# A change to a kernel

A Trainium2 kernel in raw Bass. Each change is traced through the code before it is run; then its result is given, and at the end why.

## The inputs

From the reference program:

~~~python
D_MODEL = 1024
BATCH = 1
SEQ = 256
DEPTH = 2
CONV_WIDTH = D_MODEL // 2
CONV_HEAD_DIM = 64
N_CONV_HEADS = CONV_WIDTH // CONV_HEAD_DIM
CONV_K = 3
SSM_WIDTH = D_MODEL - CONV_WIDTH
SSM_GROUP = 16
SSM_GROUPS = SSM_WIDTH // SSM_GROUP
SSM_STATE = 64
MIX_WIDTH = CONV_WIDTH + SSM_WIDTH
IN_COLS = 3 * CONV_WIDTH + SSM_WIDTH
D_FF = ((8 * D_MODEL // 3 + 127) // 128) * 128
PLE_DIM = 256
EPS = 1e-6
DT_MIN = 1e-3
DT_MAX = 1e-1
kernel_name = "hymba_style_conv_s5_macaron_trunk"
~~~

The reference program's inputs, by name, type and shape:

~~~text
x: float32 [1, 256, 1024]
p: float32 [2, 1, 256, 256]
ffn1_norm: float32 [2, 1024]
ffn1_w_gate: float32 [2, 1024, 2816]
ffn1_w_up: float32 [2, 1024, 2816]
ffn1_w_down: float32 [2, 2816, 1024]
mix_norm: float32 [2, 1024]
w_in: float32 [2, 1024, 2048]
conv_w: float32 [2, 3, 512]
conv_b: float32 [2, 512]
ssm_A_re: float32 [2, 32, 64]
ssm_A_im: float32 [2, 32, 64]
ssm_B_re: float32 [2, 32, 64, 16]
ssm_B_im: float32 [2, 32, 64, 16]
ssm_C_re: float32 [2, 32, 16, 64]
ssm_C_im: float32 [2, 32, 16, 64]
ssm_D: float32 [2, 32, 16]
ssm_log_dt: float32 [2, 32]
glu_w: float32 [2, 512, 512]
glu_b: float32 [2, 512]
conv_out_norm: float32 [2, 512]
ssm_out_norm: float32 [2, 512]
w_out: float32 [2, 1024, 1024]
ffn2_norm: float32 [2, 1024]
ffn2_w_gate: float32 [2, 1024, 2816]
ffn2_w_up: float32 [2, 1024, 2816]
ffn2_w_down: float32 [2, 2816, 1024]
ple_norm: float32 [2, 1024]
ple_w_gate: float32 [2, 1024, 1024]
ple_w_proj: float32 [2, 256, 1024]
final_norm: float32 [1024]
~~~

## The kernel

This version passes the check below. Parts that the changes do not touch are left out, as marked.

~~~python
import math
from contextlib import ExitStack
import concourse.bass as bass
from concourse import mybir
F32 = mybir.dt.float32
F32R = mybir.dt.float32r
I32 = mybir.dt.int32
ALU = mybir.AluOpType
ACT = mybir.ActivationFunctionType
P = 128
D = 1024
SEQ = 256
DEPTH = 2
# ... lines 14 to 16 left out
NCH = CW // P
# ... lines 18 to 23 left out
SLOTS = 3
# ... lines 25 to 36 left out
U_PROJ = U_FFN2 + 3 * NFC
U_GATE = U_PROJ + 1
# ... lines 39 to 41 left out
V_NORM = [0, 8, 16, 24]
V_CW, V_CB, V_GB, V_GA, V_GS = 32, 44, 48, 52, 56
# ... lines 44 to 57 left out
ACC = (2, 3, 4, 5)
# ... lines 59 to 67 left out
def trunk(nc, x, p, ffn1_norm, ffn1_w_gate, ffn1_w_up, ffn1_w_down, mix_norm, w_in, conv_w, conv_b,
# ... lines 69 to 71 left out
    with ExitStack() as ctx:
        def sb(name, shape, dt=F32):
            return ctx.enter_context(nc.sbuf_tensor(name, shape, dt))
        def sem(name):
            return ctx.enter_context(nc.semaphore(name))
        ps = ctx.enter_context(nc.psum_tensor("ps", [P, 8, 512], F32))
        raw = sb("raw", [P, SLOTS, UNIT])
        wH = sb("wH", [P, SLOTS, UNIT], F32R)
        wL = sb("wL", [P, SLOTS, UNIT], F32R)
# ... lines 81 to 87 stand in the diff
        pTH = sb("pTH", [P, 2, SEQ], F32R)
        pTL = sb("pTL", [P, 2, SEQ], F32R)
        pvec = sb("pvec", [P, P])
        pvT = sb("pvT", [P, DEPTH, P])
# ... lines 92 to 109 left out
        hidb = bufB[:, 512:1024].rearrange("p (t k c) -> p t k c", t=NT, k=2)
        hTb = hTf[:].rearrange("p k (t n) -> p t k n", t=NT)
        u4 = bufB[:, :].rearrange("p (b c) -> p b c", b=NB)
        bufA = sb("bufA", [P, 2048])
# ... lines 114 to 120 stand in the diff
        cy = bufA[:, 1024:2048].rearrange("p (i n) -> p i n", i=NCH)
        vv = sb("vv", [P, NCH, SEQ + 2])
        ctmp = sb("ctmp", [P, SEQ])
        pvec0 = ctmp[:, 0:P]
# ... lines 125 to 161 left out
        ld = [sem(f"ld{s}") for s in range(SLOTS)]
        first_ld, second_ld, b_ld = sem("first_ld"), sem("second_ld"), sem("b_ld")
        quarter_ld, x_half_ld = sem("quarter_ld"), sem("x_half_ld")
        wl_quarter = sem("wl_quarter")
        wh_done, wl_half, wl_done, wt_used = sem("wh_done"), sem("wl_half"), sem("wl_done"), sem("wt_used")
        x_ld = [sem(f"x_ld{t}") for t in range(NT)]
        vec0_ld, vec_ld, bc_ld, fin_ld, stored = (sem(n) for n in ("vec0_ld", "vec_ld", "bc_ld", "fin_ld", "stored"))
        consts = sem("consts")
# ... lines 170 to 176 stand in the diff
        ct_ps, ct_done, pt_ps, pth_done = sem("ct_ps"), sem("ct_done"), sem("pt_ps"), sem("pth_done")
        ptl_done, hgb_done = sem("ptl_done"), sem("hgb_done")
        ssm_ready, et_ps, et_done = sem("ssm_ready"), sem("et_ps"), sem("et_done")
        etd_done, eti_done = sem("etd_done"), sem("eti_done")
        kt_ps, kt_done = sem("kt_ps"), sem("kt_done")
        kc_ps, kc_done, kc_full, taps_done = sem("kc_ps"), sem("kc_done"), sem("kc_full"), sem("taps_done")
        rsx_done, ems_done, z_out, u4a_done, u4d_done = (
            sem("rsx_done"), sem("ems_done"), sem("z_out"), sem("u4a_done"), sem("u4d_done"))
        du_ps, dle_done = sem("du_ps"), sem("dle_done")
        diag_done, rsb_ps, rsb_done, us_done = sem("diag_done"), sem("rsb_ps"), sem("rsb_done"), sem("us_done")
        c_out, cv_done = sem("c_out"), sem("cv_done")
        dl_ps, rot_in, scan_done, rot_out, s_done, y_ps = (
            sem("dl_ps"), sem("rot_in"), sem("scan_done"), sem("rot_out"), sem("s_done"), sem("y_ps"))
        convd_done, sq_done, sqs_done, st_ps, msy_done, rsy_done = (
            sem("convd_done"), sem("sq_done"), sem("sqs_done"), sem("st_ps"), sem("msy_done"),
            sem("rsy_done"))
        yh_done, yl_done, xa_done = sem("yh_done"), sem("yl_done"), sem("xa_done")
        ysq_done, cub_done, tanh_done, zg_done = sem("ysq_done"), sem("cub_done"), sem("tanh_done"), sem("zg_done")
        zt_ps, ze_done, zgh_done, zgl_done, s0_done = (
            sem("zt_ps"), sem("ze_done"), sem("zgh_done"), sem("zgl_done"), sem("s0_done"))
        glu_h0, th2_done, yy_done = sem("glu_h0"), sem("th2_done"), sem("yy_done")
        pp_done, gate_done, gx_done = sem("pp_done"), sem("gate_done"), sem("gx_done")
        pool_link, dve_link, fin_done, passed = sem("pool_link"), sem("dve_link"), sem("fin_done"), sem("passed")
        fin_x, fin_ms, fin_act, last_half = sem("fin_x"), sem("fin_ms"), sem("fin_act"), sem("last_half")
        PER_SLOT = UNITS // SLOTS
# ... lines 202 to 207 stand in the diff
            return l * sum(UA) + sum(UA[:h + 1])
        def placed_dve(l, h):
            return 32 * l + 16 * (h + 1) - placed_act(l, h)
        def y_at(k, i):
# ... lines 212 to 215 left out
        def vectors(engine, l, part=slice(None)):
            rows = [(V_NORM[0], ffn1_norm), (V_NORM[1], mix_norm), (V_NORM[2], ffn2_norm), (V_NORM[3], ple_norm),
# ... lines 218 to 233 left out
        def _(sp):
# ... lines 235 to 291 left out
            def at(w, l):
# ... lines 293 to 303 left out
            def next_vectors(l):
                sp.wait_ge(pvt_done, l)
# ... lines 306 to 329 left out
            sp.wait_ge(x_ready, DEPTH * 16 + 12)
# ... lines 331 to 336 left out
        def _(act):
            nc.scalar.preload_act_table_set("silu_and_others")
            def split(l, n, slot, load, between=None):
# ... lines 340 to 345 left out
                for a in range(2):
                    if a == 1 and between:
                        between()
                    if a == 1 and halves:
                        act.wait_ge(ld[slot], 32)
                    w = slice(a * UNIT // 2, (a + 1) * UNIT // 2)
                    nc.scalar.activation(wH[:, slot, w], raw[:, slot, w], ACT.Copy).then_inc(wh_done, 1)
            def split_at(l, n, between=None):
                split(l, n, n % SLOTS, n // SLOTS + 1, between)
            def squares(l, m, t):
# ... lines 356 to 358 left out
                if m == 0:
                    nc.scalar.activation(vv[:, :, 2:SEQ + 2], xres[:, t, :].rearrange("p (i n) -> p i n", i=NCH), ACT.Square,
                                         accum_out=ssq[:, t:t + 1]).then_inc(ssq_done, 1)
                    return
                nc.scalar.activation(bufB[:, :], xres[:, t, :], ACT.Square,
# ... lines 364 to 378 stand in the diff
                norm_H(l, m, 1)
                squares(l, m, 0)
                squares(l, m, 1)
                norm_H(l, m, 2)
                norm_H(l, m, 3)
                split_at(l, second)
            def mixer_norm(l):
# ... lines 386 to 390 left out
                for g in range(2):
                    nc.scalar.activation(kcf.rearrange("p (x g c) -> p g x c", g=2, c=GRP)[:, g],
                                         ps[:, g, 0:256].rearrange("p (x c) -> p x c", c=GRP), ACT.Copy).then_inc(kt_done, 1)
# ... lines 394 to 398 left out
                nc.scalar.activation(kcf, ps[:, 0, :], ACT.Copy).then_inc(kc_done, 1)
                E_turned(l, 0, 2)
                def diagonals():
                    for t in range(NT):
                        act.wait_ge(rsx_done, l * 2 + (t + 1))
                        nc.scalar.activation(diag[:, t, :], ident[:], ACT.Copy, scale=rs[:, t:t + 1]).then_inc(diag_done, 1)
                split_at(l, U_IN + 2, diagonals)
                act.wait_ge(rsb_ps, l + 1)
                nc.scalar.activation(rsb[:], ps[:, 4, 0:SEQ], ACT.Copy).then_inc(rsb_done, 1)
                if l not in EI_EARLY:
                    E_turned(l, 1, 0)
            def E_turned(l, r, b):
# ... lines 411 to 413 left out
                nc.scalar.activation((ETr, ETi)[r][:, 4 * b:4 * b + 4, :],
                                     ps[:, E_BANKS[r][b], :].rearrange("p (b c) -> p b c", b=4),
                                     ACT.Copy).then_inc(et_done, 1)
            def silus(l, f, i, unit_b, between=None):
                for t in range(NT):
# ... lines 419 to 424 left out
                    nc.scalar.activation(sil[:, t, :], ps[:, t, 0:FC], ACT.Silu,
                                         scale=rs[:, t:t + 1]).then_inc(sil_done, 1)
            def hidden_H(l, f, i):
# ... lines 428 to 430 left out
                nc.scalar.activation(hTH[:], hTf[:], ACT.Copy).then_inc(hh_done, 1)
            def last_hidden_H(l, f):
                act.wait_ge(ht_turned, l * (2 * NFC) + (f + 1) * NFC)
                for t in range(NT):
# ... lines 435 to 439 left out
                    nc.scalar.activation(hTH[:, :, t * P:(t + 1) * P],
                                         ps[:, 6, :].rearrange("p (k n) -> p k n", k=2)[:, :, t * P:(t + 1) * P],
                                         ACT.Copy).then_inc(hh_done, 1)
            def vectors_turned(l, first):
                act.wait_ge(pvt_ps, l + 1)
                nc.scalar.activation(pvT[:, l, first:P], ps[:, 7, first:P], ACT.Copy).then_inc(pvt_done, 1)
            def c_turned(l, r):
                act.wait_ge(ct_ps, l * 2 + (r + 1))
                for g in range(2):
                    src = ps[64 * g:64 * g + 64, TURNED[r], :].rearrange("p (b g h) -> p b g h", b=NB, g=2)
                    nc.scalar.activation((cr, nci)[r][64 * g:64 * g + 64], src[:, :, g, :], ACT.Copy,
                                         scale=(1.0, -1.0)[r]).then_inc(ct_done, 1)
            def p_turned(l):
                act.wait_ge(pt_ps, l + 1)
                nc.scalar.activation(pTH[:], ps[:, TURNED[2], :].rearrange("p (k n) -> p k n", k=2),
                                     ACT.Copy).then_inc(pth_done, 1)
            def ffn(l, f):
                base = FFN_BASE[f]
# ... lines 458 to 467 left out
                def step(i):
                    hidden_H(l, f, i - 1)
                    for part in range(3):
                        if part == 2:
                            silus(l, f, i, i * 3 + base)
                        u = base + 1 + part
                        split(l, i * 3 + u, u % SLOTS, i + (u // SLOTS + 1))
                        if part == 0 and f == 0 and isinstance(i, int):
                            c_turned(l, 0)
                            c_turned(l, 1)
                            p_turned(l)
# ... lines 479 to 482 left out
            def split_y(l, k, gain):
# ... lines 484 to 486 left out
                for i in range(NCH):
# ... lines 488 to 491 left out
                    nc.scalar.activation(uH[:, y_at(k, i), :], src[:, i, :], ACT.Copy,
                                         scale=pvT[:, l, gain + i:gain + i + 1]).then_inc(yh_done, 1)
# ... lines 494 to 496 left out
            def mixer(l):
                def drive_in(h):
                    act.wait_ge(us_done, l * 2 + (h + 1))
                    for n in range(UA[h]):
                        s, q = n % 4, n // 4
                        nc.scalar.activation(u4q[32 * s:32 * s + 32, 2 * h:2 * h + 2, q, :], zq(h)[32 * q:32 * q + 32, :, :, s],
                                             ACT.Copy).then_inc(u4a_done, 1)
                def drive_evac(h):
# ... lines 505 to 507 left out
                    for n in range(2):
                        nc.scalar.activation(dlT[:, 512 * n:512 * n + 512], ps[:, 2 + 2 * n + h, :], ACT.Copy).then_inc(dle_done, 1)
                def place_taps(k):
                    for s in range(T - k):
                        nc.scalar.activation(taps[32 * s:32 * s + 32, :, 32 * (s + k):32 * (s + k) + 32],
                                             kc[32 * (3 - k):32 * (3 - k) + 32], ACT.Copy).then_inc(taps_done, 1)
                def conv_first(i):
                    act.wait_ge(z_out, l * 4 + (i // 2 + 1))
                    nc.scalar.activation(cy[:, i, :], vv[:, i, 2:SEQ + 2], ACT.Identity,
                                         scale=pvT[:, l, V_CW + NCH * 2 + i:V_CW + NCH * 2 + i + 1],
                                         bias=pvT[:, l, V_CB + i:V_CB + i + 1]).then_inc(cv_done, 1)
                def y_squares(h):
                    act.wait_ge(y_ps, l * 2 + (h + 1))
                    nc.scalar.activation(by_group(t1[:, 512 * h:512 * h + 512]), yg(h), ACT.Square, scale=GELU_B).then_inc(ysq_done, 1)
                def gelu_tanh(h):
                    at = slice(512 * h, 512 * h + 512)
                    act.wait_ge(cub_done, l * 2 + (h + 1))
                    nc.scalar.activation(th[:, at], t1[:, at], ACT.Tanh, scale=GELU_C).then_inc(tanh_done, 1)
                def gelu_evac(h):
                    act.wait_ge(zt_ps, l * 2 + (h + 1))
                    nc.scalar.activation(zgq[:, h], ps[:, 4 + h, :].rearrange("p (k e c) -> p k e c", k=T, e=2),
                                         ACT.Copy, scale=0.5).then_inc(ze_done, 1)
                def gelu_H(h):
                    act.wait_ge(ze_done, l * 2 + (h + 1))
                    if h == 1:
                        act.wait_ge(wt_used, used(l, U_IN + 7))
                    dst = hTH[:] if h == 0 else uH[:, NCH + 2:NCH + 4, :]
                    nc.scalar.activation(dst, zgT[:, 2 * h:2 * h + 2, :], ACT.Copy).then_inc(zgh_done, 1)
# ... lines 536 to 542 stand in the diff
                drive_evac(0)
                act.wait_ge(kc_full, l + 1)
                place_taps(0)
                drive_in(1)
# ... lines 547 to 551 left out
                act.wait_ge(pvt_done, l + 1)
                nc.scalar.activation(hgb[:], pvT[:, l, V_GB:V_GB + NCH], ACT.Copy, scale=0.5).then_inc(hgb_done, 1)
# ... lines 554 to 572 left out
                for i in range(NCH):
# ... lines 574 to 577 left out
                    nc.scalar.activation(thv[:, i, :], ps[:, GLU_BANKS[i], 0:SEQ], ACT.Tanh,
                                         bias=hgb[:, i:i + 1], scale=0.5).then_inc(th2_done, 1)
# ... lines 580 to 583 left out
            def embedding(l):
                for q in range(4):
                    act.wait_ge(wt_used, used(l, U_PROJ))
                    nc.scalar.activation(pp[:, q // 2, (q % 2) * 512:(q % 2) * 512 + 512],
                                         ps[:, SIDE_BANKS[q], :], ACT.Copy, scale=0.5).then_inc(pp_done, 1)
# ... lines 589 to 591 left out
                def gate(q):
# ... lines 593 to 596 left out
                    elif q >= 2:
                        act.wait_ge(wt_used, used(l, U_GATE + 3))
                    if q >= 2:
                        act.wait_ge(gx_done, l * 4 + (q - 1))
                    nc.scalar.activation(bufB[:, (q % 2) * 512:(q % 2) * 512 + 512], ps[:, 2 + q, :], ACT.Tanh,
                                         scale=rs[:, q // 2:q // 2 + 1]).then_inc(gate_done, 1)
# ... lines 603 to 626 left out
            def first_norm():
# ... lines 628 to 632 left out
                nc.scalar.activation(pvT[:, 0, 0:KD], ps[:, 7, 0:KD], ACT.Copy).then_inc(pvt0_done, 1)
# ... lines 634 to 636 left out
                for k in range(4):
# ... lines 638 to 640 left out
                    nc.scalar.activation(wH[:, 0, w], raw[:, 0, w], ACT.Copy).then_inc(wh_done, 1)
# ... lines 642 to 649 left out
            def finish(t):
                act.wait_ge(rs_done, 3 * DEPTH + (t + 1))
                act.wait_ge(fin_x, t + 1)
                nc.scalar.activation(pp[:, t, 0:512], pp[:, t, 0:512], ACT.Copy, scale=rs[:, t:t + 1]).then_inc(fin_act, 1)
# ... lines 654 to 656 left out
            for l in range(DEPTH):
# ... lines 658 to 662 left out
                norm(l, 3, U_GATE, U_GATE + 1)
                embedding(l)
        @block.vector
        def _(dve):
# ... lines 667 to 673 left out
            def half_split(l, n, slot, a):
                w = slice(a * UNIT // 2, (a + 1) * UNIT // 2)
                dve.wait_ge(wh_done, l * (2 * UNITS) + n * 2 + (a + 3))
                nc.vector.tensor_tensor(wL[:, slot, w], raw[:, slot, w], wH[:, slot, w].bitcast(F32),
                                        ALU.subtract).then_inc((wl_half, wl_done)[a], 1)
            def split(l, n, slot):
                half_split(l, n, slot, 0)
# ... lines 681 to 705 stand in the diff
                    s = scale if isinstance(scale, float) else scale[:, t:t + 1]
                    at = xres[:, t, 512 * h:512 * h + 512]
                    nc.vector.scalar_tensor_tensor(at, ps[:, banks[2 * t + h], :], s, at, ALU.mult, ALU.add).then_inc(say, 1)
            def into_norm(l, m, banks, scale, acc, unit, first, second):
                residual(l, 0, banks, scale, acc_t0, l * 5 + acc, x_ready)
                half_norm(l, m, 0)
                residual(l, 1, banks, scale, wt_used, used(l, unit), x_ready)
                split_at(l, first)
                half_norm(l, m, 1)
                split_at(l, second)
# ... lines 716 to 723 stand in the diff
                half_norm(l, 1, 1)
                split_at(l, U_IN + 1)
                E_turned(l, 0, 1)
                E_turned(l, 0, 3)
                half_split(l, U_IN + 2, (U_IN + 2) % SLOTS, 0)
# ... lines 729 to 734 left out
            def hidden(l, f, i, between=None):
                for t in range(NT):
                    if t == 1 and between:
                        between()
# ... lines 739 to 741 left out
            def hidden_L(l, f, i):
                dve.wait_ge(hh_done, l * (2 * NFC + 2) + i + (f * (NFC + 1) + 1))
                nc.vector.tensor_tensor(hTL[:], hTf[:], hTH[:].bitcast(F32), ALU.subtract).then_inc(hl_done, 1)
# ... lines 745 to 757 left out
            def ffn(l, f):
                base = FFN_BASE[f]
                def between():
# ... lines 761 to 770 left out
                def params_L():
                    dve.wait_ge(pth_done, l + 1)
                    nc.vector.tensor_tensor(pTL[:], ps[:, TURNED[2], :].rearrange("p (k n) -> p k n", k=2),
                                            pTH[:].bitcast(F32), ALU.subtract).then_inc(ptl_done, 1)
                def step(i, turned=True, params=False, split_first=False):
                    hidden_L(l, f, i - 1)
                    for part in range(3):
                        u = base + 1 + part
                        if part == 2:
                            hidden(l, f, i)
                            if split_first:
                                split(l, i * 3 + u, u % SLOTS)
                            if turned:
                                turn_blocks(l, f, i)
                        if part < 2 or not split_first:
                            split(l, i * 3 + u, u % SLOTS)
                        if part == 0 and params:
                            params_L()
# ... lines 789 to 797 left out
                for t in range(NT):
                    dve.wait_ge(hh_done, l * (2 * NFC + 2) + (f * (NFC + 1) + NFC + t))
                    nc.vector.tensor_tensor(hTL[:, :, t * P:(t + 1) * P],
                                            ps[:, 6, :].rearrange("p (k n) -> p k n", k=2)[:, :, t * P:(t + 1) * P],
                                            hTH[:, :, t * P:(t + 1) * P].bitcast(F32), ALU.subtract).then_inc(hl_done, 1)
# ... lines 803 to 809 left out
            def c_evac(l, h):
                dve.wait_ge(wt_used, used(l, U_IN + 2 + 2 * h))
                dve.wait_ge(rsb_done, l * 2 + 2)
                nc.vector.tensor_tensor(cy[:, 2 * h:2 * h + 2, :], ps[:, Z_BANKS[0], :].rearrange("p (i n) -> p i n", i=2),
                                        two(rsb2), ALU.mult).then_inc(c_out, 1)
# ... lines 815 to 835 left out
            def rotate_in(l, h):
# ... lines 837 to 846 left out
                nc.vector.tensor_tensor(zi, zi, zb, ALU.subtract).then_inc(rot_in, 1)
# ... lines 848 to 853 left out
            def rotate_out(l, h):
# ... lines 855 to 862 left out
                nc.vector.tensor_tensor(sr, sr, va, ALU.subtract).then_inc(s_done, 1)
                dve.wait_ge(rot_out, l * 8 + (4 * h + 4))
                nc.vector.tensor_tensor(si_, si_, vb, ALU.add).then_inc(s_done, 1)
            def rest_y(l, k, gain):
                src = (cy, zgT)[k]
                for i in range(NCH):
                    dve.wait_ge(yh_done, l * 8 + (4 * k + i + 1))
                    nc.vector.scalar_tensor_tensor(uL[:, y_at(k, i), :], src[:, i, :], pvT[:, l, gain + i:gain + i + 1],
                                                   uH[:, y_at(k, i), :].bitcast(F32), ALU.mult, ALU.subtract).then_inc(yl_done, 1)
# ... lines 872 to 879 left out
            def conv(l, i):
# ... lines 881 to 884 left out
                nc.vector.scalar_tensor_tensor(o, vv[:, i, 0:SEQ], cw(0), o, ALU.mult, ALU.add).then_inc(convd_done, 1)
            def mixer(l):
                def cubic(h):
                    at = t1[:, 512 * h:512 * h + 512]
                    dve.wait_ge(ysq_done, l * 2 + (h + 1))
                    nc.vector.scalar_tensor_tensor(by_group(at), by_group(at), 1.0, yg(h), ALU.add, ALU.mult).then_inc(cub_done, 1)
                def gelu(h):
                    at = t1[:, 512 * h:512 * h + 512]
# ... lines 893 to 898 left out
                def gelu_L(h):
                    dve.wait_ge(zgh_done, l * 2 + (h + 1))
                    at = (slice(None), slice(NCH + 2, NCH + 4))
                    high, low = (hTH[:], hTL[:]) if h == 0 else (uH[at], uL[at])
                    nc.vector.tensor_tensor(low, zgT[:, 2 * h:2 * h + 2, :], high.bitcast(F32),
                                            ALU.subtract).then_inc(zgl_done, 1)
# ... lines 905 to 945 left out
                for h in range(2):
                    dve.wait_ge(th2_done, l * 4 + (2 * h + 2))
                    at = zgT[:, 2 * h:2 * h + 2, :]
# ... lines 949 to 954 left out
                residual(l, 0, ACC, rs_y[:, 0, :], acc_t0, l * 5 + 2, xa_done)
                residual(l, 1, ACC, rs_y[:, 0, :], wt_used, used(l, U_WOUT_A1), xa_done)
# ... lines 957 to 961 left out
            def embedding(l):
                split_at(l, U_GATE + 2)
                split_at(l, U_GATE + 3)
                def gated(q):
                    at = bufB[:, (q % 2) * 512:(q % 2) * 512 + 512]
# ... lines 967 to 969 left out
                    nc.vector.scalar_tensor_tensor(pq, at, 1.0, pq, ALU.add, ALU.mult).then_inc(gx_done, 1)
# ... lines 971 to 975 left out
                if l + 1 < DEPTH:
                    n = l + 1
                    split_at(n, 0)
                    for q in range(2):
# ... lines 980 to 995 stand in the diff
                        gated(q)
                        added(q)
                    weighted(0)
# ... lines 999 to 1004 left out
            def weighted(t):
                if t == 0:
                    dve.wait_ge(fin_ld, 16)
                dve.wait_ge(x_ready, DEPTH * 16 + 16 + 2 * t + 1)
                nc.vector.tensor_tensor(pp[:, t, 0:512], xres[:, t, 0:512], regT[:, 0:512], ALU.mult).then_inc(fin_x, 1)
            def last_mean():
                dve.wait_ge(ssq_done, 8 * DEPTH + 3)
                nc.vector.tensor_scalar(ms[:, 1:2], ssqf[:, 2:3], 1.0, EPS, ALU.mult, ALU.add).then_inc(fin_ms, 1)
                dve.wait_ge(fin_ms, 1)
                dve.wait_ge(ssq_done, 8 * DEPTH + 4)
                nc.vector.tensor_tensor(ms[:, 1:2], ms[:, 1:2], ssqf[:, 3:4], ALU.add).then_inc(fin_ms, 1)
            def finish(t):
                dve.wait_ge(rs_done, 3 * DEPTH + (t + 1))
                nc.vector.scalar_tensor_tensor(pp[:, t, 512:1024], xres[:, t, 512:1024], rs[:, t:t + 1], regT[:, 512:1024],
# ... lines 1019 to 1026 stand in the diff
                    dve.wait_ge(wh_done, k + 1)
# ... lines 1028 to 1035 stand in the diff
                half_split(0, 1, 1, 1)
            first_norm()
            for l in range(DEPTH):
                ffn(l, 0)
# ... lines 1040 to 1043 left out
                into_norm(l, 3, ACC, 0.5, 4, U_PROJ - 1, U_GATE, U_GATE + 1)
                embedding(l)
            assert links[0] == DEPTH * DVE_LINKS, links
        @block.gpsimd
        def _(pool):
# ... lines 1049 to 1053 left out
            g.affine_select(out=ident[:], in_=ident[:], compare_op=ALU.not_equal, fill=1.0, base=0,
# ... lines 1055 to 1057 left out
            for t in range(NCH):
                last = g.memset(vv[:, t, 0:2], 0.0)
# ... lines 1060 to 1100 left out
            def spread_steps(l):
                pool.wait_ge(pool_link, links[0])
                pool.wait_ge(vec_ld, (l + 1) * (16 * NPV))
                g.tensor_copy(pvec[V_LDT:V_LDT + NB, :].rearrange("b (g p) -> b g p", g=2),
                              ldt[V_LDT:V_LDT + NB, :].unsqueeze(2).to_broadcast([NB, 2, ST])).then_inc(pv_full, 1)
            def setup_E(l):
                pool.wait_ge(pvt_done, l + 1)
# ... lines 1108 to 1186 left out
                g.tensor_copy(decay[:, :, 1:NCK], v(W).unsqueeze(2).to_broadcast([P, NB, NCK - 1])).then_inc(pool_link, 1)
# ... lines 1188 to 1259 left out
            pool.wait_ge(ssq_done, 8 * DEPTH + 1)
            link(g.tensor_scalar(ms[:, 0:1], ssqf[:, 0:1], 1.0, EPS, ALU.mult, ALU.add))
            pool.wait_ge(ssq_done, 8 * DEPTH + 2)
# ... lines 1263 to 1267 left out
        def _(pe):
# ... lines 1269 to 1275 left out
            def take(l, n):
                pe.wait_ge(wl_done, l * UNITS + n + (1 + SLOTS))
            def turn_x(l, m, q):
                t, h = q // 2, q % 2
                if l + m == 0:
                    pe.wait_ge(x_half_ld if q == 0 else x_ld[t], 16)
                else:
                    pe.wait_ge(x_ready, l * 16 + (16 + 4 * m + q + 1))
                for k in range(4):
                    last = nc.tensor.transpose(ps[:, 2 + q, k * P:(k + 1) * P],
                                               xres[:, t, (4 * h + k) * P:(4 * h + k + 1) * P], ident[:])
                last.then_inc(xt_ps, 1)
            def gate_up_tile(slot, part, t, beside={}):
                for k in range(4):
                    if k in beside:
                        beside[k]()
                    at = (slice(None), 4 * part + k, slice(t * P, (t + 1) * P))
                    w = slice(512 * k, 512 * k + 512)
                    last = mm3(ps[:, t, :], uH[at], uL[at], wH[:, slot, w], wL[:, slot, w],
                               part == 0 and k == 0, part == 1 and k == 3)
                if t == 1:
                    last.then_inc(wt_used, 1)
                elif part == 1:
                    last.then_inc(gu_t0, 1)
            def gate_up(l, n, slot, part):
                take(l, n)
                for t in range(NT):
                    gate_up_tile(slot, part, t)
            def turn_vectors(l):
                pe.wait_ge(pv_full, l + 1)
                nc.tensor.transpose(ps[:, 7, 0:P], pvec[:], ident[:]).then_inc(pvt_ps, 1)
            def first_gate_up(l, f):
                base = FFN_BASE[f]
# ... lines 1309 to 1319 stand in the diff
                                turn_x(l, 2 * f, 3)
            def very_first_gate_up():
                def second_quarter():
                    pe.wait_ge(wl_half, 1)
                def third_quarter():
                    pe.wait_ge(wl_quarter, 2)
                    turn_x(0, 0, 2)
                    turn_x(0, 0, 3)
                unit0 = {1: second_quarter, 2: third_quarter, 3: lambda: take(0, 0)}
# ... lines 1329 to 1340 stand in the diff
            def rows_tile(slot, sH, sL, k0, banks, t, first, end, beside=()):
                for k in range(2):
                    at = (slice(None), k0 + k, slice(t * P, (t + 1) * P))
                    for h in range(2):
                        w = slice(D * k + 512 * h, D * k + 512 * h + 512)
                        last = mm3(ps[:, banks[2 * t + h], :], sH[at], sL[at], wH[:, slot, w], wL[:, slot, w],
# ... lines 1347 to 1351 left out
            def rows2(l, n, sH, sL, k0, banks, first, end, slot=None, say_t0=None, beside=(), between=None):
                slot = n % SLOTS if slot is None else slot
                take(l, n)
                last = rows_tile(slot, sH, sL, k0, banks, 0, first, end, beside)
                if say_t0:
                    last.then_inc(say_t0, 1)
                if between:
# ... lines 1359 to 1366 stand in the diff
            def last_down(l, f):
                done = l * (2 * NFC + 2) + (f + 1) * (NFC + 1)
                pe.wait_ge(hl_done, done - 1)
                rows2(l, FFN_BASE[f] + 3 * NFC - 1, hTH, hTL, 0, ACC, False, True, say_t0=acc_t0,
                      beside=[turn_tile0(l, (1, 3)[f])], between=lambda: pe.wait_ge(hl_done, done))
            def turn_hidden(l, f, i):
                pe.wait_ge(hid_done, l * (4 * NFC) + i * 2 + (f * 2 * NFC + 2))
                for k in range(2):
                    for t in range(NT):
                        last = nc.tensor.transpose(ps[:, 6, k * SEQ + t * P:k * SEQ + (t + 1) * P],
# ... lines 1377 to 1380 left out
            def step(l, f, i):
                base = FFN_BASE[f]
                hidden_read(l, f, i - 1)
                for part in range(2):
                    gate_up(l, i * 3 + (base - 1 + part), (base - 1 + part) % SLOTS, part)
                down(l, f, i - 1, i * 3 + (base + 1), (base + 1) % SLOTS)
            def tap_round(l, r):
                for n, (gains, tables) in enumerate(((Gr, Er), (Gi, Ei))):
                    for j in range(4):
                        b = 4 * r + j
                        for g in range(2):
                            rows = slice(ST * g, ST * g + ST)
# ... lines 1393 to 1399 left out
                    last = nc.tensor.transpose(ps[:, 0, P * r:P * r + P], kcf[:, P * r:P * r + P], ident[:])
                last.then_inc(kc_ps, 1)
            def turn_params(l, which):
                if which < 2:
# ... lines 1404 to 1410 stand in the diff
                    last.then_inc(ct_ps, 1)
                else:
                    for k in range(2):
                        for t in range(NT):
                            last = nc.tensor.transpose(ps[:, TURNED[which], k * SEQ + t * P:k * SEQ + (t + 1) * P],
                                                       pnat[:, t, k * P:(k + 1) * P], ident[:])
                    last.then_inc(pt_ps, 1)
            def ffn(l, f):
                base = FFN_BASE[f]
# ... lines 1420 to 1423 left out
                take(l, base + 2)
                for t in range(NT):
                    pe.wait_ge(hid_done, l * (4 * NFC) + (f * 2 * NFC + t + 1))
                    gate_up_tile((base + 2) % SLOTS, 0, t)
                    if f == 1 and t == 1 and l + 1 < DEPTH:
                        turn_vectors(l + 1)
                hidden_read(l, f, 0)
                take(l, base + 3)
                gate_up_tile((base + 3) % SLOTS, 1, 0)
# ... lines 1433 to 1435 left out
                gate_up_tile((base + 3) % SLOTS, 1, 1)
                if f == 0:
                    pe.wait_ge(ct_done, l * 4 + 4)
                down(l, f, 0, base + 4, (base + 4) % SLOTS, first=True)
                with pe.Fori(2, NFC - 1) as i:
                    step(l, f, i)
                i = NFC - 1
                hidden_read(l, f, i - 1)
                for part in range(2):
                    n = base + 3 * i - 1 + part
                    gate_up(l, n, n % SLOTS, part)
                n = base + 3 * i + 1
                down(l, f, i - 1, n, n % SLOTS, say_t0=down_t0, between=lambda: turn_hidden(l, f, i))
                last_down(l, f)
            def w_in_unit(l, j, beside={}):
                n = U_IN + j
                take(l, n)
                if j in (2, 3):
                    pe.wait_ge(u4a_done, placed_act(l, j - 2))
                    pe.wait_ge(u4d_done, placed_dve(l, j - 2))
                elif j in (4, 6):
                    pe.wait_ge(c_out, l * 2 + (j // 2 - 1))
                elif j in (5, 7):
# ... lines 1459 to 1470 stand in the diff
                        last = mm3(ps[:, Z_BANKS[j % 2], i * SEQ:(i + 1) * SEQ], w[:, k, c], r[:, k, c], uH[:, k, :], uL[:, k, :],
                                   k == 0, k == KD - 1)
                last.then_inc(wt_used, 1)
            def turn_E(l, r, b):
                if r == 1 and b == 0:
                    pe.wait_ge(et_done, l * 4 + 1)
# ... lines 1477 to 1491 stand in the diff
                last.then_inc(rsb_ps, 1)
            def stats(l, k):
                pe.wait_ge(sqs_done, l * 2 + (k + 1))
# ... lines 1495 to 1497 left out
            def mixer(l):
# ... lines 1499 to 1513 left out
                def turn_drive(h):
                    for n in range(2):
                        pe.wait_ge(dle_done, l * 4 + (2 * h + n + 1))
                        for p in range(4):
                            at = 512 * n + P * p
                            last = nc.tensor.transpose(ps[:, 2 + 2 * n + h, P * p:P * p + P], dlT[:, at:at + P], ident[:])
# ... lines 1520 to 1573 left out
                for h in range(2):
                    pe.wait_ge(zgl_done, l * 2 + (h + 1))
                    for i in range(NCH):
                        if h == 0 and i >= 2:
                            pe.wait_ge(z_out, l * 4 + (i + 1))
                        for k in range(2 * h, 2 * h + 2):
                            c = slice(i * P, (i + 1) * P)
                            high, low = (hTH[:, k, :], hTL[:, k, :]) if h == 0 else (uH[:, NCH + k, :], uL[:, NCH + k, :])
                            last = mm3(ps[:, GLU_BANKS[i], 0:SEQ], w[:, k, c], r[:, k, c], high, low, k == 0, k == NCH - 1)
# ... lines 1583 to 1586 left out
                rows2(l, U_WOUT_A0, uH, uL, 0, ACC, True, False)
# ... lines 1588 to 1590 left out
                rows2(l, U_WOUT_A1, uH, uL, 2, ACC, False, True, say_t0=acc_t0)
                pe.wait_ge(msy_done, l * 2 + 1)
                pe.wait_ge(yl_done, l * 8 + 6)
                rows2(l, U_WOUT_S, uH, uL, y_at(1, 0), SIDE_BANKS, True, False)
# ... lines 1595 to 1597 left out
                rows2(l, U_WOUT_S + 1, uH, uL, y_at(1, 2), SIDE_BANKS, False, True, say_t0=acc_t0,
                      beside=[turn_tile0(l, 2)])
            def embedding(l):
                if l + 1 < DEPTH:
# ... lines 1602 to 1612 stand in the diff
                        last = rows_tile((U_GATE + j) % SLOTS, uH, uL, 2 * j, ACC, 0, False, j == 3)
                    last.then_inc(acc_t0, 1)
                    for h in range(2):
                        for j in (2, 3):
                            for k in range(2):
                                at = (slice(None), 2 * j + k, slice(P, 2 * P))
                                slot, w = (U_GATE + j) % SLOTS, slice(D * k + 512 * h, D * k + 512 * h + 512)
                                last = mm3(ps[:, ACC[2 + h], :], uH[at], uL[at], wH[:, slot, w], wL[:, slot, w],
# ... lines 1621 to 1625 left out
                for t in range(NT):
                    for j in (2, 3):
                        n = U_GATE + j
                        if t == 0:
                            take(l, n)
                        last = rows_tile(n % SLOTS, uH, uL, 2 * j, ACC, t, False, j == 3, [turned] if j == 3 else ())
                        if t == 1:
                            last.then_inc(wt_used, 1)
                        elif j == 3:
# ... lines 1635 to 1641 left out
            turn_x(0, 0, 0)
# ... lines 1643 to 1668 left out
~~~

## The check

Each version is built for the chip and then run in the instruction-level simulator with its race detector on. The run must end, and the outputs must be finite and agree with the reference within bounds. A version can fail by a data race, a semaphore race, a deadlock, NaN or inf, wrong values, a read of memory that it has not written, or a refusal by the build. The simulator fills memory that was never written with NaN and refuses most reads of bytes that still belong to an earlier tile.

## Change 1, to the kernel above

~~~diff
--- before.py
+++ after.py
@@ -81,7 +81,7 @@
         xres = sb("xres", [P, NT, D])
         uH = sb("uH", [P, KD, SEQ], F32R)
         uL = sb("uL", [P, KD, SEQ], F32R)
-        tg = sb("tg", [P, 2, 512])
+        tsq = sb("tsq", [P, 512])
         hTH = sb("hTH", [P, 2, SEQ], F32R)
         hTL = sb("hTL", [P, 2, SEQ], F32R)
         hTf = sb("hTf", [P, 2, SEQ])
@@ -114,7 +114,7 @@
         pp = bufA[:, :].rearrange("p (t n) -> p t n", t=NT)
         zq = lambda h: ps[:, Z_BANKS[h], :].rearrange("p (i c s) -> p i c s", i=2, s=T)
         diag = bufA[:, 1024:1280].rearrange("p (t n) -> p t n", t=NT)
-        rsb2 = tg[:, 0, 0:SEQ]
+        rsb2 = tsq[:, 0:SEQ]
         dlT = bufA[:, 0:1024]
         sqy = bufA[:, 0:1024].rearrange("p (i n) -> p i n", i=NCH)
         t1 = bufA[:, 0:1024]
@@ -170,7 +170,7 @@
         pv_full, pvt_ps, pvt_done = sem("pv_full"), sem("pvt_ps"), sem("pvt_done")
         pvt0_ps, pvt0_done = sem("pvt0_ps"), sem("pvt0_done")
         x_ready = sem("x_ready")
-        xt_ps, tg_done, uh_done, ul_done = sem("xt_ps"), sem("tg_done"), sem("uh_done"), sem("ul_done")
+        xt_ps, uh_done, ul_done = sem("xt_ps"), sem("uh_done"), sem("ul_done")
         ssq_done, rs_done = sem("ssq_done"), sem("rs_done")
         gu_t0, sil_done, hid_done, down_t0 = sem("gu_t0"), sem("sil_done"), sem("hid_done"), sem("down_t0")
         ht_turned, hh_done, hl_done, acc_t0 = sem("ht_turned"), sem("hh_done"), sem("hl_done"), sem("acc_t0")
@@ -202,6 +202,8 @@
         FFN_BASE = (U_FFN1, U_FFN2)
         def rs_at(l, m):
             return l * 3 + (1, None, 2, 3)[m]
+        def u_at(l, m, q, k):
+            return l * 64 + 16 * m + 4 * q + k + 1
         def used(l, n):
             return l * UNITS + n + 1 + SLOTS
         def placed_act(l, h):
@@ -364,15 +366,17 @@
                                      accum_out=ssq[:, t:t + 1]).then_inc(ssq_done, 1)
             def last_squares(q):
                 act.wait_ge(x_ready, DEPTH * 16 + 16 + q + 1)
-                squared = (vv[:, 0:2, 2:SEQ + 2], vv[:, 2:4, 2:SEQ + 2], hTf[:], tg[:, 0, :].rearrange("p (i n) -> p i n", i=2))[q]
+                squared = (vv[:, 0:2, 2:SEQ + 2], vv[:, 2:4, 2:SEQ + 2], hTf[:], tsq[:].rearrange("p (i n) -> p i n", i=2))[q]
                 nc.scalar.activation(squared, xres[:, q // 2, (q % 2) * 512:(q % 2) * 512 + 512].rearrange("p (i n) -> p i n", i=2),
                                      ACT.Square, scale=1.0 / 32, accum_out=ssqf[:, q:q + 1]).then_inc(ssq_done, 1)
             def norm_H(l, m, q):
-                t, h, turn = q // 2, q % 2, q
-                act.wait_ge(tg_done, l * 16 + (4 * m + turn + 1))
-                nc.scalar.activation(uH[:, 4 * h:4 * h + 4, t * P:(t + 1) * P],
-                                     tg[:, turn % 2, :].rearrange("p (k n) -> p k n", k=4),
-                                     ACT.Copy).then_inc(uh_done, 1)
+                t, h = q // 2, q % 2
+                act.wait_ge(pvt_done, l + 1) if l + m else act.wait_ge(pvt0_done, 1)
+                act.wait_ge(xt_ps, l * 16 + (4 * m + q + 1))
+                for k in range(4):
+                    g = V_NORM[m] + 4 * h + k
+                    nc.scalar.activation(uH[:, 4 * h + k, t * P:(t + 1) * P], ps[:, 2 + q, k * P:(k + 1) * P],
+                                         ACT.Copy, scale=pvT[:, l, g:g + 1]).then_inc(uh_done, 1)
             def norm(l, m, first, second):
                 split_at(l, first)
                 norm_H(l, m, 0)
@@ -536,7 +540,6 @@
                 drive_in(0)
                 if l not in EI_EARLY:
                     E_turned(l, 1, 2)
-                act.wait_ge(ul_done, l * 16 + 8)
                 act.wait_ge(rsb_done, l * 2 + 1)
                 nc.scalar.activation(rsb2, rsb[:], ACT.Square).then_inc(rsb_done, 1)
                 split_at(l, U_IN + 3)
@@ -681,25 +684,17 @@
                 half_split(l, n, slot, 1)
             def split_at(l, n):
                 split(l, n, n % SLOTS)
-            def gained(l, m, q):
-                h, turn = q % 2, q
-                dve.wait_ge(xt_ps, l * 16 + (4 * m + q + 1))
-                if turn >= 2:
-                    dve.wait_ge(ul_done, l * 16 + (4 * m + turn - 1))
-                g = pvT[:, l, V_NORM[m] + 4 * h:V_NORM[m] + 4 * h + 4].unsqueeze(2).to_broadcast([P, 4, P])
-                nc.vector.tensor_tensor(tg[:, turn % 2, :].rearrange("p (k n) -> p k n", k=4),
-                                        ps[:, 2 + q, :].rearrange("p (k n) -> p k n", k=4), g,
-                                        ALU.mult).then_inc(tg_done, 1)
             def rest(l, m, q):
-                t, h, turn = q // 2, q % 2, q
-                dve.wait_ge(uh_done, l * 16 + (4 * m + turn + 1))
-                at = (slice(None), slice(4 * h, 4 * h + 4), slice(t * P, (t + 1) * P))
-                nc.vector.tensor_tensor(uL[at], tg[:, turn % 2, :].rearrange("p (k n) -> p k n", k=4),
-                                        uH[at].bitcast(F32), ALU.subtract).then_inc(ul_done, 1)
+                t, h = q // 2, q % 2
+                dve.wait_ge(uh_done, u_at(l, m, q, 3))
+                for k in range(4):
+                    g = V_NORM[m] + 4 * h + k
+                    at = (slice(None), 4 * h + k, slice(t * P, (t + 1) * P))
+                    nc.vector.scalar_tensor_tensor(uL[at], ps[:, 2 + q, k * P:(k + 1) * P], pvT[:, l, g:g + 1],
+                                                   uH[at].bitcast(F32), ALU.mult, ALU.subtract).then_inc(ul_done, 1)
             def half_norm(l, m, t):
-                for step in (gained, rest):
-                    for h in range(2):
-                        step(l, m, 2 * t + h)
+                for h in range(2):
+                    rest(l, m, 2 * t + h)
             def residual(l, t, banks, scale, ready, count, say):
                 dve.wait_ge(ready, count)
                 for h in range(2):
@@ -716,8 +711,6 @@
             def into_mixer(l):
                 residual(l, 0, ACC, 0.5, acc_t0, l * 5 + 1, x_ready)
                 dve.wait_ge(pvt_done, l + 1)
-                gained(l, 1, 0)
-                gained(l, 1, 1)
                 rest(l, 1, 0)
                 residual(l, 1, ACC, 0.5, wt_used, used(l, U_IN - 1), x_ready)
                 rest(l, 1, 1)
@@ -980,16 +973,14 @@
                         gated(q)
                         added(q)
                     dve.wait_ge(pvt_done, n + 1)
+                    half_split(n, 1, 1, 0)
                     half_norm(n, 0, 0)
-                    half_split(n, 1, 1, 0)
                     gated(2)
                     added(2)
                     half_split(n, 1, 1, 1)
-                    gained(n, 0, 2)
+                    rest(n, 0, 2)
                     gated(3)
-                    rest(n, 0, 2)
                     added(3)
-                    gained(n, 0, 3)
                     rest(n, 0, 3)
                 else:
                     for q in range(3):
@@ -1019,8 +1010,6 @@
                                                ALU.mult, ALU.mult).then_inc(fin_done, 1)
             def first_norm():
                 dve.wait_ge(pvt0_done, 1)
-                gained(0, 0, 0)
-                gained(0, 0, 1)
                 rest(0, 0, 0)
                 for k in range(4):
                     w = slice(512 * k, 512 * k + 512)
@@ -1028,8 +1017,6 @@
                     nc.vector.tensor_tensor(wL[:, 0, w], raw[:, 0, w], wH[:, 0, w].bitcast(F32),
                                             ALU.subtract).then_inc((wl_quarter, wl_half, wl_quarter, wl_done)[k], 1)
                 rest(0, 0, 1)
-                gained(0, 0, 2)
-                gained(0, 0, 3)
                 rest(0, 0, 2)
                 rest(0, 0, 3)
                 half_split(0, 1, 1, 0)
@@ -1309,11 +1296,15 @@
                 last_quarter = {1: lambda: turn_x(l, 0, 3)} if f == 0 else {}
                 for t in range(NT):
                     for part in range(2):
-                        pe.wait_ge(ul_done, l * 16 + (8 * f + 2 * t + part + 1))
+                        def ready(k, t=t, part=part):
+                            pe.wait_ge(ul_done, u_at(l, 2 * f, 2 * t + part, k))
+                            if t == 0 and k == 2:
+                                take(l, base + part)
+                            elif t == 1 and part == 0 and k in last_quarter:
+                                last_quarter[k]()
                         if t == 0:
                             pe.wait_ge(wl_half, l * UNITS + (base + part + 1))
-                        gate_up_tile((base + part) % SLOTS, part, t,
-                                     {2: lambda n=base + part: take(l, n)} if t == 0 else last_quarter if part == 0 else {})
+                        gate_up_tile((base + part) % SLOTS, part, t, {k: lambda k=k, ready=ready: ready(k) for k in range(4)})
                         if t == 0 and part == 0:
                             turn_x(l, 2 * f, 2)
                             if f == 1:
@@ -1329,12 +1320,16 @@
                 unit1 = {2: lambda: take(0, 1)}
                 for part in range(2):
                     for t in range(NT):
-                        pe.wait_ge(ul_done, 2 * t + part + 1)
+                        weights = (unit0, unit1)[part] if t == 0 else {}
+                        def ready(k, t=t, part=part, weights=weights):
+                            pe.wait_ge(ul_done, u_at(0, 0, 2 * t + part, k))
+                            if k in weights:
+                                weights[k]()
                         if t == 0 and part == 0:
                             pe.wait_ge(wl_quarter, 1)
                         elif t == 0:
                             pe.wait_ge(wl_half, 2)
-                        gate_up_tile(part, part, t, (unit0, unit1)[part] if t == 0 else {})
+                        gate_up_tile(part, part, t, {k: lambda k=k, ready=ready: ready(k) for k in range(4)})
                     if part == 0:
                         pe.wait_ge(pvt0_done, 1)
                         turn_vectors(0)
@@ -1359,8 +1354,7 @@
                     between()
                 rows_tile(slot, sH, sL, k0, banks, 1, first, end, beside).then_inc(wt_used, 1)
             def turn_tile0(l, m):
-                q0 = 4 if m in (1, 2) else 5
-                return {q0: lambda: turn_x(l, m, 0), q0 + 1: lambda: turn_x(l, m, 1)}
+                return {5 if m in (1, 2) else 6: lambda: (turn_x(l, m, 0), turn_x(l, m, 1))}
             def down(l, f, i, n, slot, first=False, **more):
                 pe.wait_ge(hl_done, l * (2 * NFC + 2) + i + (f * (NFC + 1) + 1))
                 rows2(l, n, hTH, hTL, 0, ACC, first, False, slot=slot, **more)
@@ -1404,7 +1398,7 @@
                     if which == 0:
                         pe.wait_ge(pvt_done, l + 1)
                         pe.wait_ge(bc_ld, (l + 1) * (16 * NBC))
-                        pe.wait_ge(tg_done, l * 16 + 4)
+                        pe.wait_ge(ul_done, u_at(l, 0, 3, 3))
                     for q in range(4):
                         last = nc.tensor.transpose(ps[:, TURNED[which], q * P:(q + 1) * P],
                                                    cnat[:, which, q, :, :].rearrange("p d c -> p (d c)"), ident[:])
@@ -1459,12 +1453,12 @@
                     pe.wait_ge(z_out, l * 4 + (j // 2 - 1))
                 w = wH[:, n % SLOTS, :].rearrange("p (k c) -> p k c", k=KD)
                 r = wL[:, n % SLOTS, :].rearrange("p (k c) -> p k c", k=KD)
-                if j == 0:
-                    pe.wait_ge(ul_done, l * 16 + 8)
                 if j < 2:
                     pe.wait_ge((kt_done, kc_done)[j], (2 * l + 2, l + 1)[j])
                 for i in range(2):
                     for k in range(KD):
+                        if j == 0 and i == 0:
+                            pe.wait_ge(ul_done, u_at(l, 1, 2 + k // 4, k % 4))
                         if (i, k) in beside:
                             beside[i, k]()
                         c = slice(i * P, (i + 1) * P)
@@ -1477,15 +1471,15 @@
                 elif r == 1 and b < 3:
                     pe.wait_ge(etd_done, l * 4 + b)
                 elif r == 1:
-                    pe.wait_ge(tg_done, l * 16 + 8)
-                elif b == 2:
-                    pe.wait_ge(tg_done, l * 16 + 6)
+                    pe.wait_ge(ul_done, u_at(l, 1, 3, 3))
+                elif b >= 2:
+                    pe.wait_ge(ul_done, u_at(l, 1, b - 2, 3))
                 for j in range(4):
                     last = nc.tensor.transpose(ps[:, E_BANKS[r][b], j * P:(j + 1) * P],
                                                (Er, Ei)[r][:, 4 * b + j, :, :].rearrange("p s c -> p (s c)"), ident[:])
                 last.then_inc(et_ps, 1)
             def spread_scale(l):
-                pe.wait_ge(tg_done, l * 16 + 8)
+                pe.wait_ge(ul_done, u_at(l, 1, 3, 3))
                 pe.wait_ge(diag_done, l * 2 + 2)
                 for t in range(NT):
                     last = mul(ps[:, 4, t * P:(t + 1) * P], ones[:], diag[:, t, :], start=True, stop=True)
@@ -1602,11 +1596,11 @@
                     pe.wait_ge(pvt_done, l + 2)
                 rows2(l, U_PROJ, pTH, pTL, 0, SIDE_BANKS, True, True,
                       between=lambda: (turn_x(l, 3, 2), turn_x(l, 3, 3)))
-                pe.wait_ge(ul_done, l * 16 + 14)
-                rows2(l, U_GATE, uH, uL, 0, ACC, True, False, between=lambda: pe.wait_ge(ul_done, l * 16 + 16))
+                pe.wait_ge(ul_done, u_at(l, 3, 1, 3))
+                rows2(l, U_GATE, uH, uL, 0, ACC, True, False, between=lambda: pe.wait_ge(ul_done, u_at(l, 3, 3, 3)))
                 rows2(l, U_GATE + 1, uH, uL, 2, ACC, False, False)
                 pe.wait_ge(pp_done, l * 4 + 4)
-                turned = {4: lambda: turn_x(l + 1, 0, 0), 5: lambda: turn_x(l + 1, 0, 1)} if l + 1 < DEPTH else {}
+                turned = {5: lambda: (turn_x(l + 1, 0, 0), turn_x(l + 1, 0, 1))} if l + 1 < DEPTH else {}
                 if l + 1 == DEPTH:
                     for j in (2, 3):
                         take(l, U_GATE + j)
~~~

### Trace

1. The diff in order.
- `tg` [P,2,512] becomes `tsq` [P,512]; `rsb2` becomes `tsq[:, 0:SEQ]`; `tg_done` goes; `u_at` is added.
- `last_squares` uses `tsq`. ScalarE `norm_H` reads `ps[:, 2+q]` directly, four activations, four `uh_done`.
- The mixer loses a `ul_done` wait before the `rsb2` write.
- VectorE `gained` goes. `rest` reads PSUM, four `ul_done`. `half_norm`, `into_mixer`, `embedding` and `first_norm` are reordered.
- PE `first_gate_up` and `very_first_gate_up` wait per k; `turn_tile0` and `turned` merge two turns under one key.
- `turn_params`, `w_in_unit`, `turn_E`, `spread_scale` and PE `embedding` get new `ul_done` counts.

2. Counts. `u_at` = 64l+16m+4q+k+1. Each norm makes 4 q × 4 k = 16 increments, four norms make 64. First: u_at(0,0,0,0)=1. Middle: u_at(0,2,1,3)=40, which is 32+4+4. Last: u_at(1,3,3,3)=128. VectorE issues q as 0,1,2,3 in every norm: `into_mixer` does 0, 1, then `half_norm(l, 1, 1)` does 2, 3; `embedding` does 0,1 then 2 then 3. Only ScalarE raises `uh_done` and only VectorE raises `ul_done` in printed lines, so no foreign increment meets a wait.

3. Operands. The activation takes fp32 PSUM in, F32R SBUF out, and scale `pvT[:, l, g:g+1]`, a [P,1] operand as `split_y` uses. The `scalar_tensor_tensor` has one PSUM input, one SBUF tensor, one pointer scalar; the Trainium skill's PSUM page allows VectorE one PSUM tensor input, pointer scalars not counted. All start at partition 0, so no quadrant mismatch. The value is x·g − uH, as before.

4. Do ScalarE and VectorE collide in bank 2+q? `rest` waits `uh_done` at u_at(l,m,q,3), after all four ScalarE reads of that bank. While VectorE reads bank 2, ScalarE is past its `norm_H` reads of that bank. ScalarE waits `xt_ps` 16l+4m+q+1, raised on the last of four transposes into the bank. Closed.

5. Are gains present? For l+m=0 the wait is `pvt0_done`, covering columns 0:8, exactly V_NORM[0]. Otherwise `pvt_done` ≥ l+1. Could ScalarE wait on its own later increment for l=1? PE `embedding` waits `pvt_done, l + 2` before `U_PROJ`, and the turns for layer 1 come after that; in the version before, which passes, `norm_H` already waited for those turns through `tg_done`, so ScalarE turns those vectors before. Closed.

6. Bank release now means `ul_done`. FFN: gate/up waits reach u_at(l,2f,3,3) before any `down` into ACC (2..5). `turn_params` waits the same. Embedding: `U_GATE` tile 0 writes banks 2,3 after u_at(l,3,1,3); tile 1 writes 4,5 after u_at(l,3,3,3). `spread_scale` writes bank 4 after all of norm 1. Good.

7. `turn_E`: r=0 b=2 waits q0, b=3 waits q1. `E_BANKS` is left out. Both old waits were one `tg_done` 6 at b=2; the new pair is right if b=2 uses bank 2 and b=3 bank 3, and nothing printed contradicts this. r=1 b=3 waits all of norm 1.

8. `w_in_unit` j=0: i=0, k=0 waits u_at(l,1,2,0), which implies q0 and q1 complete; k=4 waits u_at(l,1,3,0); k=7 waits u_at(l,1,3,3). Each covers both halves of `uL[:, k, :]`. Could `Z_BANKS[0]` be bank 5, still being read for q3? j=0 and j=1 wait `kt_done` and `kc_done`, whose copies read banks 0/1 and 0, which points to Z_BANKS in 0,1. No evidence of overlap.

9. `first_gate_up`: q=2t+part matches the rows 4·part+k and the columns of tile t. The old `take` at k=2 for t=0 stays; `turn_x(l,0,3)` at t=1, part 0, k=1 stays. Default arguments bind `ready`, `t`, `part`, so closures hold. At k=1 PE waits ul q2 k1, then `x_ready` of `added(3)`; VectorE passes `rest(n,0,2)` then `gated(3)`, `added(3)` without PE. `very_first`: part 0 t 1 waits q2 while VectorE goes q0, quarters, q1, q2, q3; turns 2 and 3 are issued at k=2 of the first tile. No cycle.

10. `embedding` reorder on VectorE. `half_split(n, 1, 1, 0)` now precedes `half_norm(n,0,0)`. It waits for ScalarE's half of unit 1. If ScalarE does `norm_H` 0 and 1 first, those need `xt_ps`, hence `added(0)` and `added(1)`, already done. If the split comes first, it needs slot 1 of `U_GATE + 2`, released by PE at j=2, t=1, before the turns in j=3. Neither needs `rest`. `rest(n,0,2)` before `gated(3)`: `norm_H(n,0,2)` needs PE's turn 2, which needs ul q0, unit 0 and `added(2)`, all earlier. If ScalarE's `gate(3)` comes first, it needs `gx_done` 4l+2, that is `gated(1)`. No cycle; ScalarE's embedding order is left out but either order works.

11. Merged turns. `rows2` passes `beside` to both tiles and the old keys were 4, 5, 6; keys 5 and 6 were already in use, so the new ones are reachable. Turns 0 and 1 wait `x_ready` for both tile-0 residual halves, raised without tile 1. Bank 2 and 3 are read by then, while tile 1 of the down products writes 4 and 5.

12. uH overwrite. For layer 1 norm 0, `norm_H` q=0 writes tile-0 columns while PE still reads tile-1 columns of `U_GATE + 3`. Disjoint, and PE matmuls complete in program order per the Trainium skill's TensorE page, so `xt_ps` covers earlier reads.

13. Removed wait before `rsb2`. It guarded `tg` against `rest`; `tsq` has no such reader. Layer 0's `c_evac` reads precede later `x_ready`, which PE waits for before layer 1's `xt_ps`, which ScalarE waits for. Later uH overwrites in `split_y` follow PE products, themselves after `ul_done`. `tsq` shape 512 fits `last_squares`, and 256 fits `two(rsb2)`. SBUF shrinks by 2 KiB per partition.

14. Weighing. No printed line gives a fault. The riskiest new access is PE's reuse of banks 2 to 5 in the mixer while VectorE still reads them: closed for bank 4 and the late E bank by `u_at(l, 1, 3, 3)`, and for b=2 and b=3 by the per-bank waits, subject to the unseen `E_BANKS`. The forecast is a pass, with a data race there as the leading alternative.

Verdict before the run: it passes the check (chance of passing: 83 in 100).

### Result

The version passed the check. It also gave the right result on a Trainium2 chip.

## Why change 1 passed

A near version failed with a data race:

~~~text
PsumBankConflict: PSUM bank conflict (core 0): DVE READ(ps) and the earlier Activation READ(ps) both use PSUM bank 2, partitions 0-31, and nothing orders them: the earlier instruction is Activation instruction #16 and engine DVE is only synchronized with Activation instructions through #13.
Prior Instruction I-579 : ACT Activation out=[dt.float32r@uH_set+768:[[2048, 128], [1, 128]]] in=[dt.float32@ps_set+1408:[[4096, 128], [1, 128]], 0, dt.float32@pvT_set+3:[[256, 128], [1, 1]], 0] func=ActivationFunctionType.Copy  update:S[uh_done]++1
[cut]
~~~

From that version to this one:

~~~diff
--- before.py
+++ after.py
@@ -687,7 +687,7 @@
             def rest(l, m, q):
                 t, h = q // 2, q % 2
+                dve.wait_ge(uh_done, u_at(l, m, q, 3))
                 for k in range(4):
                     g = V_NORM[m] + 4 * h + k
-                    dve.wait_ge(uh_done, u_at(l, m, q, k))
                     at = (slice(None), 4 * h + k, slice(t * P, (t + 1) * P))
                     nc.vector.scalar_tensor_tensor(uL[at], ps[:, 2 + q, k * P:(k + 1) * P], pvT[:, l, g:g + 1],
@@ -974,6 +974,6 @@
                         added(q)
                     dve.wait_ge(pvt_done, n + 1)
+                    half_split(n, 1, 1, 0)
                     half_norm(n, 0, 0)
-                    half_split(n, 1, 1, 0)
                     gated(2)
                     added(2)
@@ -1355,6 +1355,5 @@
                 rows_tile(slot, sH, sL, k0, banks, 1, first, end, beside).then_inc(wt_used, 1)
             def turn_tile0(l, m):
-                q0 = 4 if m in (1, 2) else 5
-                return {q0: lambda: turn_x(l, m, 0), q0 + 1: lambda: turn_x(l, m, 1)}
+                return {5 if m in (1, 2) else 6: lambda: (turn_x(l, m, 0), turn_x(l, m, 1))}
             def down(l, f, i, n, slot, first=False, **more):
                 pe.wait_ge(hl_done, l * (2 * NFC + 2) + i + (f * (NFC + 1) + 1))
@@ -1602,5 +1601,5 @@
                 rows2(l, U_GATE + 1, uH, uL, 2, ACC, False, False)
                 pe.wait_ge(pp_done, l * 4 + 4)
-                turned = {4: lambda: turn_x(l + 1, 0, 0), 5: lambda: turn_x(l + 1, 0, 1)} if l + 1 < DEPTH else {}
+                turned = {5: lambda: (turn_x(l + 1, 0, 0), turn_x(l + 1, 0, 1))} if l + 1 < DEPTH else {}
                 if l + 1 == DEPTH:
                     for j in (2, 3):
~~~

The easiest place to break is one PSUM bank now read by two engines. `norm_H` reads `ps[:, 2 + q, ...]` four times on ScalarE, and `rest` reads the same bank four times on VectorE. The line that keeps them apart is `dve.wait_ge(uh_done, u_at(l, m, q, 3))`, placed before the k loop: for l=0, m=0, q=0 it waits for 4, so all four ScalarE reads are complete.

The near version waited inside the loop for `u_at(l, m, q, k)`, which is 1 at k=0. Its message fits exactly. `ps_set+1408` is 2·512+384, bank 2, k=3; `uH_set+768` is row 3; `pvT_set+3` is gain column 3. That read is Activation instruction #16, while DVE is synchronized only through #13, the k=0 read. Each wait covered the `uH` bytes that VectorE needed, but those before k=3 did not cover the bank.

The deciding rule is in the message and in the Trainium skill's PSUM page: different engines must not access one bank × quadrant at once, two reads and disjoint columns included. The message names partitions 0-31. The other three hunks do not touch this pair; their separate effect is not run. The chip result of the passing version was right.

The trace in hindsight. The forecast was right. Step 4 decided it: it asked about a ScalarE and VectorE collision in bank 2+q and closed it with the wait on `u_at(l,m,q,3)`. Recounted: 1, 40 and 128 in step 2; `tg` at 4096 bytes against `tsq` at 2048 in step 13.

Steps 7 and 8 rest on the left-out values of `E_BANKS` and `Z_BANKS`. Step 10 rests on ScalarE's left-out embedding order, and step 11 on how the left-out part of `rows_tile` fires `beside`. The pass shows no checker fault from any of these. Step 14 ranked PE's reuse of banks 2 to 5 as riskiest; the near run points to the pair of step 4 instead.

To carry over. When a change makes two engines read the same PSUM bank directly, check that each read of the second engine is ordered against every access of the first engine to that bank in the quadrant, not just against the access to the slice whose data it needs; here the second engine waits for the first engine's last access.
